# A change to a kernel

A Trainium2 kernel in Tile. Each change is traced through the code before it is run; then its result is given, and at the end why.

## The inputs

From the reference program:

~~~python
D_MODEL = 1024
BATCH = 1
SEQ = 256
DEPTH = 2
GRID_W = 64
CTX_LEN = 256
N_MIXERS = 2
N_ATT_LAYERS = (DEPTH + 1) // 2
N_MLSTM_LAYERS = DEPTH // 2
ATT_HEADS = 8
ATT_KV_HEADS = 2
ATT_GROUP = ATT_HEADS // ATT_KV_HEADS
ATT_HEAD_DIM = D_MODEL // ATT_HEADS
ROPE_PAIRS_PER_AXIS = ATT_HEAD_DIM // 4
ROPE_THETA = 10000.0
Q_BLOCK = 128
MLSTM_HEADS = 4
MLSTM_V_DIM = D_MODEL // MLSTM_HEADS
MLSTM_QK_DIM = MLSTM_V_DIM // 2
MLSTM_CONV_W = 3
MLSTM_CHUNK = 64
D_FF = 2816
N_MOD = 9
DEEPNORM_ALPHA = (2.0 * DEPTH) ** 0.25
DEEPNORM_BETA = (8.0 * DEPTH) ** -0.25
LN_EPS = 1e-5
RMS_EPS = 1e-6
kernel_name = "hybrid_gqa_mlstm_macaron_dit"
_drawn_inputs = setup_inputs
def setup_inputs(seed: int = 0) -> dict:
    key = jax.random.key(seed)
    ks = jax.random.split(key, 24)
    D = D_MODEL
    HQK = MLSTM_HEADS * MLSTM_QK_DIM
    HV = MLSTM_HEADS * MLSTM_V_DIM
    att_cols = (ATT_HEADS + 2 * ATT_KV_HEADS) * ATT_HEAD_DIM
    ml_cols = 2 * HQK + HV + D + 4 * MLSTM_HEADS
    def nrm(k, shape, scale):
        return jax.random.normal(k, shape, jnp.float32) * scale
    forget_b = jnp.linspace(3.0, 6.0, MLSTM_HEADS, dtype=jnp.float32)
    gnoise = nrm(ks[15], (N_MLSTM_LAYERS, 4, MLSTM_HEADS), 0.1)
    gate_b = gnoise + jnp.stack([jnp.zeros_like(forget_b), forget_b, jnp.zeros_like(forget_b), forget_b], axis=0)[None]
    return {
        "x": nrm(ks[0], (BATCH, SEQ, D), 1.0),
        "c": nrm(ks[1], (BATCH, D), 1.0),
        "ctx": nrm(ks[2], (BATCH, CTX_LEN, D), 1.0),
        "c_ctx": nrm(ks[3], (D,), 1.0),
        "ada_w": nrm(ks[4], (DEPTH, D, N_MOD * D), 0.5 * D ** -0.5),
        "ada_b": nrm(ks[5], (DEPTH, N_MOD * D), 0.02),
        "ln_g": 1.0 + nrm(ks[6], (DEPTH, 3, D), 0.02),
        "ln_b": nrm(ks[7], (DEPTH, 3, D), 0.02),
        "ffn_w_in": nrm(ks[8], (DEPTH, 2, D, 2 * D_FF), D ** -0.5),
        "ffn_w_out": nrm(ks[9], (DEPTH, 2, D_FF, D), DEEPNORM_BETA * D_FF ** -0.5),
        "att_w_in": nrm(ks[10], (N_ATT_LAYERS, D, att_cols), D ** -0.5),
        "att_q_gain": 1.0 + nrm(ks[11], (N_ATT_LAYERS, ATT_HEAD_DIM), 0.02),
        "att_k_gain": 1.0 + nrm(ks[12], (N_ATT_LAYERS, ATT_HEAD_DIM), 0.02),
        "att_w_out": nrm(ks[13], (N_ATT_LAYERS, D, D), DEEPNORM_BETA * D ** -0.5),
        "ml_w_in": nrm(ks[14], (N_MLSTM_LAYERS, D, ml_cols), D ** -0.5),
        "ml_gate_b": gate_b.reshape(N_MLSTM_LAYERS, 4 * MLSTM_HEADS),
        "ml_conv_w": nrm(ks[16], (N_MLSTM_LAYERS, MLSTM_CONV_W, 2 * HQK), MLSTM_CONV_W ** -0.5),
        "ml_conv_b": nrm(ks[17], (N_MLSTM_LAYERS, 2 * HQK), 0.02),
        "ml_norm_g": 1.0 + nrm(ks[18], (N_MLSTM_LAYERS, D), 0.02),
        "ml_w_out": nrm(ks[19], (N_MLSTM_LAYERS, D, D), DEEPNORM_BETA * D ** -0.5),
    }
def setup_inputs(seed=0):
    import zlib
    import numpy as np
    out = dict(_drawn_inputs(seed))
    spreads = {}
    factors = {'ctx': 3.983,
     'ada_b': 6.562,
     'att_q_gain': 23.268,
     'att_k_gain': 28.307,
     'ml_conv_b': 8.0,
     'ml_norm_g': 47.761}
    for name, (base, spread) in spreads.items():
        noise = np.random.default_rng([zlib.crc32(name.encode()), seed]).standard_normal(out[name].shape)
        drawn = base * np.exp(spread * noise) if base else spread * noise
        out[name] = __import__('jax').numpy.asarray(drawn.astype(out[name].dtype))
    for name, factor in factors.items():
        out[name] = (out[name] * factor).astype(out[name].dtype)
    return out
~~~

## The kernel

This version passes the check below. Parts that the changes do not touch are left out, as marked.

~~~python
import math
from contextlib import ExitStack
import numpy as np
import concourse.bass as bass
import concourse.tile as tile
from concourse import mybir
F32 = mybir.dt.float32
F32R = mybir.dt.float32r
BF16 = mybir.dt.bfloat16
I32 = mybir.dt.int32
AF = mybir.ActivationFunctionType
ALU = mybir.AluOpType
AX = mybir.AxisListType
PSUM = bass.MemoryType.PSUM
P = 128
D = 1024
ND = D // P
T = 512
TL = 256
LAT = (0, 256)
CTX = (256, 512)
BOTH = (0, 512)
NF = 22
NFH = 11
ALPHA = (2.0 * 2) ** 0.25
LINE = 16
BLOCK = 64
SH = 16
SHM = 48
LN_EPS = 1e-5
RMS_EPS = 1e-6
HEADS = 8
# ... lines 33 to 40 stand in the diff
EIGHTH = (2, 4)
FILLED = {6: (0, 1, 2), 7: (3, 4, 5)}
LEAD = 4
# ... lines 44 to 48 left out
S1B = 5
# ... lines 50 to 61 left out
RAWSTEP = {(0, 7): 'v', (1, 4): 'r'}
RAWX = 1
FAFTER = 2
# ... lines 65 to 70 stand in the diff
LASTK = 6
MLASTSTEP = {(0, 7, 2): 'bmccccccc'}
LEADSTEP = {
# ... lines 74 to 91 left out
V_GAIN = 284
V_N = 320
C_ID = 0
# ... lines 95 to 108 stand in the diff
    def __init__(self, b, chunks, sh=0, seen=None):
        super().__init__(b, chunks, sh)
        self.all = dict([seen.kept]) if seen else {}
    def __call__(self, i, w=P):
        c, o = divmod(i * P, 1024)
        if c not in self.all:
            self.all[c] = self.b.chunk(self.chunks[c], self.sh(c))
        h, l = self.all[c]
        return h[:, o : o + w], l[:, o : o + w]
class Body:
    def __init__(self, ctx, tc, a, out):
        self.tc, self.nc, self.a, self.out = tc, tc.nc, a, out
        self.n = 0
        self.sp = ctx.enter_context(tc.tile_pool(name="sp", bufs=1))
        self.pp = ctx.enter_context(tc.tile_pool(name="pp", bufs=1, space=PSUM))
        self.later, self.running = [], []
        self.fence = {}
        self.fine = False
        self.nraw, self.spare = 0, None
    def t(self, shape, dt=F32, tag=None, bufs=None, pool=None):
        self.n += 1
        kw = {"bufs": bufs} if bufs else {}
        return (pool or self.sp).tile(list(shape), dt, name=f"t{self.n}", tag=tag or f"u{self.n}", **kw)
    def tmp(self, w=512):
        return self.t([P, 512], tag="tmp", bufs=6)[:, :w]
    def small(self, w=16):
        return self.t([P, 16], tag="small", bufs=18)[:, :w]
    def mm(self):
        return self.t([P, 512], tag="mm", bufs=6, pool=self.pp)
    def ps(self):
        return self.t([P, 512], tag="ps", bufs=2, pool=self.pp)
    def raw(self, src):
        self.nraw += 1
        if self.spare and self.nraw % (RAW + 1) == 0:
            r = self.t([P, 1024], tag="rawx", bufs=1, pool=self.spare)
        else:
            r = self.t([P, 1024], tag="raw", bufs=RAW)
        self.nc.sync.dma_start(r, src)
        return r
# ... lines 148 to 158 stand in the diff
        for i in range(n):
            c = slice(i * 1024 // n, (i + 1) * 1024 // n)
            xs, hs, ls = (x, h, l) if n == 1 else (x[:, c], h[:, c], l[:, c])
            self.behind(self.nc.vector.tensor_tensor(out=ls, in0=xs, in1=hs.bitcast(F32), op=ALU.subtract))
    def behind(self, ins):
        last = self.fence.get(ins.ins.engine)
# ... lines 165 to 173 stand in the diff
        mm(out, wh, xl, start=False, stop=False)
        mm(out, wl, xh, start=False, stop=last)
    def x(self, d, g):
        return self.xh[:, d, g[0] : g[1]], self.xl[:, d, g[0] : g[1]]
    def rsqrt(self, v, w, eps, scale=1.0):
# ... lines 179 to 181 left out
    def rsqrt_half(self, x, w, pin=lambda ins: ins):
        V = self.nc.vector
# ... lines 184 to 186 left out
        pin(V.tensor_tensor(out=z, in0=z, in1=x, op=ALU.mult))
        pin(V.scalar_tensor_tensor(u, z, 10.0 / 3.0, z, ALU.subtract, ALU.mult))
        pin(V.scalar_tensor_tensor(y, u, 5.0, y, ALU.add, ALU.mult))
        pin(V.tensor_tensor(out=z, in0=y, in1=y, op=ALU.mult))
        pin(V.scalar_tensor_tensor(z, z, 27.0 / 512.0, x, ALU.mult, ALU.mult))
        pin(V.scalar_tensor_tensor(y, z, 0.5625, y, ALU.subtract, ALU.mult, reverse0=True))
        return y
    def setup(self):
# ... lines 195 to 198 left out
        self.mean1, self.half = col[:, 1:2], col[:, 3:4]
        self.ones, self.mean, self.most = (col[:, i : i + 1].broadcast_to([P, P]) for i in range(3))
        self.h = self.t([P, ND, T])
        self.xh = self.t([P, ND, T + BLOCK], F32R)
        self.xl = self.t([P, ND, T + BLOCK], F32R)
        self.ident = self.t([P, P])
# ... lines 205 to 216 stand in the diff
    def silu(self, pin=lambda ins: ins):
        for v in range(2):
            pin(self.nc.scalar.activation(self.cb[:, v, :], self.cb[:, v, :], AF.Silu))
    def setup_rest(self):
        nc, a = self.nc, self.a
        n = 4 * ND + 2
        first = self.cols[:, LINE : LINE + n]
# ... lines 224 to 227 left out
        self.two = first[0:2, 4 * ND : n]
        one = first[:, 3 * ND : 4 * ND]
        nc.vector.tensor_scalar(one, one, 1.0, None, ALU.add)
    def setup_last(self):
        self.pin(self.nc.sync.dma_start(self.vec, self.a["vec"]))
        self.pin(self.nc.sync.dma_start(self.ident, self.a["const"][:, C_ID : C_ID + P]))
# ... lines 234 to 240 stand in the diff
        nc = self.nc
        to = self.mod[layer, dt // ND][:, v, dt % ND : dt % ND + 1]
        ins = nc.vector.scalar_tensor_tensor(
            self.tmp().bitcast(BF16), r, 1.0, self.cb[:, v, :], ALU.mult, ALU.mult, accum_out=to
# ... lines 245 to 247 left out
    def ada(self, layer, dt, vecs=(0, 1)):
        r = self.ada_load(layer, dt)
        for v in vecs:
            self.ada_dot(r, layer, dt, v)
# ... lines 252 to 257 left out
    def shift_(self, layer, ch, vs=slice(0, 2), ds=slice(0, ND), o=None):
# ... lines 259 to 262 left out
    def scale1(self, layer, ch, vs=slice(0, 2), ds=slice(0, ND), o=None):
# ... lines 264 to 267 left out
    def half_gate(self, layer, ch, n=2):
        o = self.shift_(layer, ch, slice(0, n))
        self.nc.vector.tensor_scalar(o[:, :n], o[:, :n], 0.5, None, ALU.mult)
        return o
# ... lines 272 to 274 left out
    def ln_mod(self, layer, i, mod, n=2):
        V = self.nc.vector
        g, b = self.ln_cols(layer, i)
        ab = self.modv()
        V.tensor_scalar(ab[:, 0], g, ALPHA, None, ALU.mult)
        V.tensor_scalar(ab[:, 1], b, ALPHA, None, ALU.mult)
        ml, ch = mod
        s = self.scale1(ml, ch + 1, slice(0, n))
        sh = self.shift_(ml, ch, slice(0, n))
        gb = [x[:, None, :].broadcast_to([P, n, ND]) for x in (g, b)]
        d = self.modv()
        V.tensor_tensor(out=d[:, :n], in0=s[:, :n], in1=gb[1], op=ALU.mult)
        V.tensor_tensor(out=d[:, :n], in0=d[:, :n], in1=sh[:, :n], op=ALU.add)
        V.tensor_tensor(out=s[:, :n], in0=s[:, :n], in1=gb[0], op=ALU.mult)
        return ab, s, d
    def add_sum(self, g, d):
        t0, t1 = g
        if d == ND - 1 and g == LAT:
            return
        if d == 0:
            self.s1[g] = self.t([P, TL], tag="s1", bufs=S1B)
            return
        s = self.s1[g]
        self.nc.vector.tensor_tensor(out=s, in0=self.h[:, 0, t0:t1] if d == 1 else s, in1=self.h[:, d, t0:t1], op=ALU.add)
    def pin(self, ins):
        return self.tc.keep_in_program_order(ins)
    def advance(self, i):
        if next(self.running[i], self) is self:
            self.running.pop(i)
    def steps(self, text):
        for c in text:
            if c in "bB":
                self.running.append(self.begin(LAT if c == "b" else CTX))
            else:
                self.advance(len(self.running) - 1 if c.isupper() else 0)
    def norm(self, g, coef, keep=True, nxt=True, alone=False):
        nc, V, S = self.nc, self.nc.vector, self.nc.scalar
        mm = lambda *k, **kw: self.pin(nc.tensor.matmul(*k, **kw))
        t0, t1 = g
        w = t1 - t0
        n = w // P
        raw = alone and nxt
# ... lines 317 to 328 left out
        for d in range(ND):
# ... lines 330 to 332 left out
            if raw:
                c = coef()[1][:, v, d : d + 1]
                xh = self.xh[:, d, TL:T]
# ... lines 336 to 339 left out
            if d in (SQA if alone else SQPE):
                sums[d] = q, q
                continue
            eng = nc.gpsimd if d in (POOLA if alone else POOLD) else V
            if eng not in sums:
                sums[eng] = q, None
            else:
                a, s2 = sums[eng]
                s2 = s2 or self.t([P, TL], tag="s1", bufs=S1B)
                eng.tensor_tensor(out=s2, in0=a, in1=q, op=ALU.add)
                sums[eng] = s2, s2
        yield
        var = self.ps()
        last = self.h[:, ND - 1, t0:t1]
        if most:
            for i in range(n):
                mm(var[:, n + i : n + i + 1], cols(last, i), self.mean1, start=True, stop=True)
# ... lines 357 to 360 left out
        pin = self.pin
        if most:
            dl = self.ps()
# ... lines 364 to 372 left out
        dg = self.tmp(w)
        pin(V.tensor_tensor(
            out=dg.rearrange("p (n f) -> p n f", n=n), in0=self.ident[:, None, :].broadcast_to([P, n, P]),
            in1=r[:, :, None].broadcast_to([P, n, P]), op=ALU.mult,
        ))
        if most:
            dls = self.t([P, TL], tag="dl", bufs=1)
            pin(V.tensor_copy(dls, dl[:, :w]))
            eng = [nc.gpsimd if d in (APA if alone else APD) else V for d in range(ND)]
            for d in range(ND):
                if eng[d] is not V:
                    z = self.h[:, d, t0:t1]
                    eng[d].tensor_tensor(out=z, in0=z, in1=dls, op=ALU.subtract)
        yield
        rb = self.ps()
        mm(rb[:, :w], self.ones, dg, start=True, stop=True)
        rs = self.t([P, TL], tag="rs", bufs=2) if keep and nxt else None
        if raw:
            S.copy(rs, rb[:, :w])
            dr = self.t([P, TL], tag="s1", bufs=S1B)
            V.scalar_tensor_tensor(dr, dls, -1.0, rs, ALU.mult, ALU.mult)
            self.raw_norm = rs, dr
        for d in range(ND):
            yield
            z = self.h[:, d, t0:t1]
            if most and eng[d] is V:
                V.tensor_tensor(out=z, in0=z, in1=dls, op=ALU.subtract)
            ab, c, e = coef()
            x = self.tmp(w)
            xh = self.xh[:, d, t0:t1]
# ... lines 403 to 410 left out
    def modulate(self, z, d, g, c, e, eng):
        t0, t1 = g
        x = self.tmp(t1 - t0)
        xh = self.xh[:, d, t0:t1]
        self.nc.scalar.activation(xh, z, AF.Identity, bias=e, scale=c)
        self.nc.scalar.activation(x, z, AF.Identity, bias=e, scale=c)
        eng.tensor_tensor(out=self.xl[:, d, t0:t1], in0=x, in1=xh.bitcast(F32), op=ALU.subtract)
    def residual(self, n, pin=lambda ins: ins):
        for _ in range(min(n, len(self.later))):
            z, a, b, r = self.later.pop(0)
            if b is None:
                self.nc.scalar.activation(z, z, AF.Copy, scale=a)
# ... lines 423 to 435 stand in the diff
            us = []
            for o in (pa, pu):
                c, u = self.small(2), self.tmp(n)
                V.tensor_copy(c, o[:, n : n + 2])
                V.tensor_tensor(out=u, in0=o[:, :n], in1=rs, op=ALU.mult)
                V.scalar_tensor_tensor(u, dr, c[:, 0:1], u, ALU.mult, ALU.add)
                us.append((u, c[:, 1:2]))
            (a, ea), (u, eu) = us
            nc.scalar.activation(sl, a, AF.Silu, bias=ea)
            V.scalar_tensor_tensor(sl, u, eu, sl, ALU.add, ALU.mult)
        else:
# ... lines 447 to 472 stand in the diff
                y = self.mm()
                for i in range(NFH):
                    gh, gl = self.gt[hf * NFH + i]
                    self.mm3(y[:, : t1 - t0], w(d * NFH + i), (gh[:, t0:t1], gl[:, t0:t1]), i == 0, i == NFH - 1)
                    self.steps(steps.get((int(g == CTX), d - (ND - TAIL), i), ""))
                for gg in groups:
# ... lines 479 to 484 left out
            w_in, w_out = self.a["ffn_in"][li], self.a["ffn_out"][li]
            stream = lambda j: Stream(self, [w_in[2 * j + i] for i in range(2)])
            for hf in range(2):
                js = list(range(hf * NFH, (hf + 1) * NFH))[0 if hf else done :]
                if hf == 0 and not start:
                    first = js[:LEAD]
                    ws = {j: Keep(self, [w_in[2 * j + i] for i in range(2)], SH) for j in first}
                    assert len(self.running) == 1
                    k0, k1 = range(ND // 2), range(ND // 2, ND)
                    for j in first[:-1]:
                        unit_in(j, ws[j], LAT, LEADSTEP[li])
                    j = first[-1]
                    ps = unit_in(j, ws[j], LAT, ks=k0)
                    assert not self.running
                    pc = unit_in(first[0], ws[first[0]], CTX, ks=k0)
                    ws[j](ND)
                    unit_in(first[0], ws[first[0]], CTX, ks=k1, ps=pc)
# ... lines 502 to 512 stand in the diff
                    call("in", j)
# ... lines 514 to 520 stand in the diff
                    call("out", hf, d)
                if body < ND:
                    w = Keep(self, w.chunks, SH, w)
                    self.fine = True
                    for g in groups:
# ... lines 526 to 531 stand in the diff
        w_in = a["ffn_in"][layer * 2 + 1]
        with self.tc.tile_pool(name="ffnl", bufs=1) as gp:
            t = lambda shape, dt=F32, **k: self.t(shape, dt, pool=gp, **k)
            self.gp, self.gt, self.gw, self.gn = gp, {}, TL, NF
            self.spare = gp
# ... lines 537 to 549 stand in the diff
            for j, p in enumerate(ps):
                if j == RAWX:
                    self.steps(8 * "x")
                self.ffn_g(j, *p, LAT, True)
            assert not self.running
            row, old = t([P, D]), t([P, 2, D])
# ... lines 556 to 583 left out
            ws = {}
# ... lines 585 to 608 left out
            for tt in range(2):
# ... lines 610 to 614 left out
                at = lambda i, c: self.h[:, 4 * i : 4 * i + 4, TL:T][:, c.start // TL : c.stop // TL, :]
# ... lines 616 to 637 left out
    def mix_unit(self, gate, groups, d, w, g, base, ks, total, steps={}):
        t0, t1 = g
# ... lines 640 to 644 left out
    def mix_sum(self, gate, groups, d, y, g, total):
        V = self.nc.vector
        t0, t1 = g
# ... lines 648 to 654 left out
    def token_product(self, o, ws, w, tt, step=lambda k: None, ks=range(ND)):
        c = slice(tt * P, (tt + 1) * P)
        mm = self.nc.tensor.matmul
# ... lines 658 to 663 left out
    def attention(self, gate, side):
        nc, V, S, a = self.nc, self.nc.vector, self.nc.scalar, self.a
        with self.tc.tile_pool(name="att", bufs=1) as gp:
# ... lines 667 to 676 left out
            def part(blk, tt, step=lambda k: None, ks=range(ND)):
                if blk not in ws:
                    ws[blk] = Keep(self, [a["att_in"][blk, i] for i in range(2)], SHM)
                if blk % 2 == 0 and ks[0] == 0:
                    acc[blk // 2, tt] = self.mm()
                o = acc[blk // 2, tt]
                self.token_product(o[:, blk % 2 * TL : (blk % 2 + 1) * TL], ws[blk], TL, tt, step, ks)
# ... lines 684 to 786 left out
            wait, kept, qs = [], [], {}
            def turns(n, most=2):
                for _ in range(most):
                    if wait and wait[0][0] <= n:
                        wait.pop(0)[1]()
# ... lines 792 to 817 left out
            w0, w1 = (Keep(self, [w_out[h * 4 + i] for i in range(4)], lambda c, h=h: SH if h or c == 3 else 0) for h in range(2))
# ... lines 819 to 828 left out
            def rest(n):
# ... lines 830 to 834 left out
                if n in TURNAT:
                    wait.pop(TURNAT[n])[1]()
# ... lines 837 to 869 left out
    def mlstm(self, gate, side):
        nc, V, S, a = self.nc, self.nc.vector, self.nc.scalar, self.a
        with self.tc.tile_pool(name="ml", bufs=1) as gp:
            t = lambda shape, dt=F32, **k: self.t(shape, dt, pool=gp, **k)
            raw = self.tmp(4 * P)
            nc.sync.dma_start(raw, a["const"][:, C_MASK : C_MASK + 4 * P])
            mask, unit, two = t([P, 2, P], F32R), t([P, P], F32R), t([P, 64], F32R)
# ... lines 877 to 885 left out
            def product(w, i, g, o=None, step=lambda k: None):
                o = self.mm() if o is None else o
                c = slice(0, TL) if g == LAT else slice(*g)
                for k in range(ND):
                    self.mm3(o[:, c], w(i * ND + k), self.x(k, g), k == 0, k == ND - 1)
                    step(k)
                return o
# ... lines 893 to 912 left out
            for n, (ws, i, to) in enumerate(jobs):
# ... lines 914 to 919 left out
                if n == MH:
                    rows = [t([P, 2, TL], k[1], tag=k[0], bufs=2) for k in (("ewc", F32), ("pch", F32R), ("pcl", F32R)) for _ in range(2)]
                    rows = [(x if x.dtype == F32 else x.bitcast(F32)).rearrange("p n f -> p (n f)") for x in rows]
                    gs = rows.pop(0)
                    S.activation(gs, o, AF.Identity, bias=self.vec[:, V_GATEB : V_GATEB + 1], scale=1.0)
                    columns = self.gate_rows(gs, t, *rows)
                else:
# ... lines 927 to 932 stand in the diff
            def values(blk, tt):
                o = self.mm()
# ... lines 935 to 939 left out
                if blk and tt != 2:
                    while wait:
                        l, o2, h = wait.pop(0)
                        V.tensor_tensor(out=l, in0=o2, in1=h.bitcast(F32), op=ALU.subtract)
            for n, (blk, tt) in enumerate(((0, 2), (0, 3), (0, 0), (0, 1), (1, 2), (1, 3))):
# ... lines 945 to 949 left out
                    w_o(0)
                if n == 1:
# ... lines 952 to 957 stand in the diff
                    for s in range(4):
                        nc.tensor.matmul(
                            st[s // 2][:, (s % 2) * TL : (s % 2 + 1) * TL], kT[:, hd, s * P : (s + 1) * P], qT[:, hd, :],
# ... lines 961 to 963 left out
                st = self.st
# ... lines 965 to 979 left out
                for s in range(2):
                    ks = slice(dr, 4, 2) if s == dr else slice(3 * s, 3 * s + 1)
# ... lines 982 to 989 left out
            def outer(hd, dr, pw, hs):
                row = dr * 32 + hd
                for tt in range(2):
                    o = self.mm()
                    ks = [2, 3] + ([0, 1][: tt + 1] if dr == 0 else [0, 1][tt:])
# ... lines 995 to 1031 left out
            for n in range(len(units) + 3):
# ... lines 1033 to 1038 left out
                if 1 <= n <= len(units):
                    hd, dr = units[n - 1]
                    outer(hd, dr, pws[n - 1], hss[hd])
                for i in [i for i in range(ND) if OAT[i] == n]:
                    o = product(w_o, i, LAT)
                    S.activation(sg[:, i, :], o[:, :TL], AF.Tanh, scale=0.5)
                    nc.gpsimd.tensor_scalar(sg[:, i, :], sg[:, i, :], 0.5, 0.5, ALU.mult, ALU.add)
# ... lines 1046 to 1051 stand in the diff
            w = Keep(self, [a["ml_out"][i] for i in range(ND)], SH)
            assert not self.later
            ys = [self.mm() for _ in range(MLU)]
            for ks in (range(ND - 2), range(ND - 2, ND)):
# ... lines 1056 to 1065 left out
        nc, V, S = self.nc, self.nc.vector, self.nc.scalar
# ... lines 1067 to 1081 left out
        V.tensor_tensor(out=kd[:, TL:T], in0=gs[0:64, TL:T], in1=sm[:, TL:T], op=ALU.add)
        V.tensor_tensor(out=kd[:, 0:TL], in0=gs[0:64, 0:TL], in1=sm[:, 0:TL], op=ALU.subtract)
# ... lines 1084 to 1086 left out
        V.tensor_tensor(out=m1[F], in0=sm[F, TL : TL + 1], in1=lf[F, TL : TL + 1], op=ALU.add)
        V.tensor_tensor(out=m1[B], in0=sm[B, T - 1 : T], in1=lf[B, T - 1 : T], op=ALU.add)
        V.tensor_tensor(out=m0, in0=m0, in1=m1, op=ALU.max)
# ... lines 1090 to 1094 left out
        V.tensor_tensor(out=em, in0=sm[:, 0:TL], in1=cm, op=ALU.add)
        S.activation(em, em, AF.Exp, scale=-1.0)
        self.cm = t([P, TL], F32R)
        S.copy(self.cm[0:64], cm)
        V.tensor_tensor(out=self.cm[64:P], in0=cm, in1=self.cm[0:64].bitcast(F32), op=ALU.subtract)
# ... lines 1100 to 1107 left out
def start(b):
    nc, pin = b.nc, b.pin
    V, S = nc.vector, nc.scalar
    mm = lambda *k, **kw: pin(nc.tensor.matmul(*k, **kw))
    dma = lambda *k: pin(nc.sync.dma_start(*k))
    acc = [b.mm() for _ in range(6)] + [b.ps()]
    dots = b.ps()
    ec = b.cols[:, BLOCK:].rearrange("p (d c v) -> p d c v", d=ND, c=2)
    raws, blocks, ws, rows, xs = {}, {}, {}, {}, {}
# ... lines 1117 to 1156 left out
        pin(V.tensor_tensor(out=ec[:, d, chs], in0=x[:, chs], in1=b.b01[:, d, chs, None].broadcast_to([P, n, 2]), op=ALU.add))
# ... lines 1158 to 1165 left out
    def modulated(d):
        jobs = []
        for v, g in enumerate((LAT, CTX)):
            z, x, xh = b.h[:, d, g[0] : g[1]], b.tmp(TL), b.xh[:, d, g[0] : g[1]]
            jobs.append((z, x, xh, ec[:, d, 0, v : v + 1], ec[:, d, 1, v : v + 1], b.xl[:, d, g[0] : g[1]]))
            b.later.append((z, ALPHA, None, None))
        for i in range(2):
            for v, (z, x, xh, e, c, _) in enumerate(jobs):
# ... lines 1174 to 1176 left out
                else:
                    last = pin(S.activation(o, z, AF.Identity, bias=e, scale=c))
# ... lines 1179 to 1181 left out
        return pin(V.tensor_tensor(out=l, in0=x, in1=h.bitcast(F32), op=ALU.subtract))
# ... lines 1183 to 1202 left out
    for _ in range(WARM):
# ... lines 1204 to 1211 left out
    for d in range(ND):
# ... lines 1213 to 1226 left out
        for x in xs[d]:
            last = low(*x)
# ... lines 1229 to 1243 left out
    b.fence[last.ins.engine] = last
    for j in range(NSTART):
        b.ffn_g(j, *(acc + [dots])[2 * j : 2 * j + 2], BOTH)
def emit(ctx, tc, a, out):
    b = Body(ctx, tc, a, out)
# ... lines 1249 to 1261 stand in the diff
            if key not in made:
# ... lines 1263 to 1295 stand in the diff
    f = lambda n: np.asarray(inputs[n])
    A = {}
    xt = np.concatenate([f("x")[0], f("ctx")[0]], axis=0).T
    A["xt"] = xt.reshape(ND, P, T).transpose(1, 0, 2)
    A["c2"] = np.stack([f("c")[0], f("c_ctx")])
    w = f("ada_w")[0, :, : 2 * D].reshape(ND, P, 2, ND, P)
    part = lambda d, chs: w[:, :, list(chs), d].reshape(len(chs), -1, P, len(chs) * P).transpose(0, 2, 1, 3).reshape(-1, P, 1024)
    A["ada_p"] = np.stack([np.resize(part(d, chs), (2, P, 1024)) for d, chs in PEDOT.items()])
    A["ada_w"] = f("ada_w").transpose(0, 2, 1).reshape(2, 72, P, D)
    c2t = A["c2"].reshape(2, ND, P).transpose(2, 1, 0)
# ... lines 1306 to 1313 stand in the diff
    A["ffn_last"] = f("ffn_w_out")[1, 1].reshape(NF, P, D)
    A["ln_row"] = np.stack([f("ln_g")[1, 2], f("ln_b")[1, 2]]).reshape(2, 4, TL)
    cols = lambda x: x.reshape(-1, P).T
    vec = np.zeros((P, V_N), np.float32)
# ... lines 1318 to 1338 left out
    for r0, s0 in ((0, 0), (32, 8), (64, 4), (96, 12)):
# ... lines 1340 to 1343 left out
    for r0, s0 in ((0, 0), (32, 8), (64, 4), (96, 12)):
# ... lines 1345 to 1355 left out
    tab = np.stack([np.stack([cos, cos], axis=1), np.stack([sin, -sin], axis=1)])
    const[:, C_ROPE : C_ROPE + 2 * TL] = tab.reshape(2, TL, P).transpose(2, 0, 1).reshape(P, 2 * TL)
    A["const"] = const
    return A
def kernel(**inputs):
# ... lines 1361 to 1367 stand in the diff
        arrays[f"in_{name}"] = x
        a[name] = nc.dram_tensor(f"in_{name}", x.shape, mybir.dt.from_np(x.dtype), kind="ExternalInput").ap()
    out = nc.dram_tensor("out_0_dram", _OUT, F32, kind="ExternalOutput").ap()
    with _tile.TileContext(nc) as tc, ExitStack() as ctx:
# ... lines 1372 to 1375 left out
~~~

## The check

Each version is built for the chip and then run in the instruction-level simulator with its race detector on. The run must end, and the outputs must be finite and agree with the reference within bounds. A version can fail by a data race, a semaphore race, a deadlock, NaN or inf, wrong values, a read of memory that it has not written, or a refusal by the build. The simulator fills memory that was never written with NaN and refuses most reads of bytes that still belong to an earlier tile. Tile gives a tile its slot at its first write; tiles of one tag take their slots in the order in which the code first writes them, while other ready work may be reordered; a deadlock over slots is found when the kernel is built.

## Change 1, to the kernel above

~~~diff
--- before.py
+++ after.py
@@ -33,8 +33,8 @@
 MH = 4
 QK_SCALE = 128.0 ** -0.5
 BIG = 1.0e30
-RAW = 3
-WB = 7
+RAW = 5
+WB = 6
 NSTART = 4
 PEDOT = {0: (0, 1), 1: (0, 1), 2: (1,), 3: (1,), 5: (1,)}
 WARM = 5
@@ -65,6 +65,17 @@
 LAG = 2
 TURNAT = {3: 0, 5: 1, 9: 1, 12: 0}
 QAHEAD = 1
+FIRST = 6
+GONE = 7
+FLIP = 56
+OUTADD = (2, 5, 8)
+DOTS = {
+    1: {**{("in", j): 2 for j in (6, 8, 10, 12, 15, 18, 21)}, **{("out", 0, d): 2 for d in range(6)},
+        ("out", 0, 6): 4, ("out", 0, 7): 4, **{("out", 1, d): 2 for d in range(3)}, ("out", 1, 3): 4},
+    2: {**{("in", j): 2 for j in (6, 8, 10, 12, 15, 18, 21)}, **{("out", 0, d): 2 for d in range(6)},
+        ("out", 0, 6): 4, ("out", 0, 7): 4, **{("out", 1, d): 2 for d in range(3)}, ("out", 1, 3): 4},
+    "ml": {**{("key", n): 1 for n in range(5)}, **{("val", n): 1 for n in range(6)}, **{("unit", n): 1 for n in range(9)}, ("unit", 9): 2, ("unit", 10): 2},
+}
 TAILSTEP = {(0, 3, 1): 'bmccccccc', (1, 0, 2): 'c', (1, 0, 6): 'v', (1, 1, 7): 'rxxxxxxxx'}
 MTAILSTEP = {(0, 7, 0): 'bmccccccc', (1, 0, 3): 'c', (1, 1, 0): 'v', (1, 6, 0): 'r', (1, 7, 2): 'xxxxxxxx'}
 LASTROW = 9
@@ -95,14 +106,16 @@
 C_MASK = 128
 C_ROPE = C_MASK + 2 * TL
 C_N = C_ROPE + 4 * P
+def part_k(part, k):
+    return part * ND + k
 class Stream:
-    def __init__(self, b, chunks, sh=0):
-        self.b, self.chunks, self.kept = b, chunks, (None, None)
+    def __init__(self, b, chunks, sh=0, added=()):
+        self.b, self.chunks, self.kept, self.added = b, chunks, (None, None), added
         self.sh = sh if callable(sh) else lambda c: sh
     def __call__(self, i, w=P):
         c, o = divmod(i * P, 1024)
         if self.kept[0] != c:
-            self.kept = (c, self.b.chunk(self.chunks[c], self.sh(c)))
+            self.kept = (c, self.b.chunk(self.chunks[c], self.sh(c), c in self.added))
         h, l = self.kept[1]
         return h[:, o : o + w], l[:, o : o + w]
 class Keep(Stream):
@@ -148,11 +161,18 @@
     def pair(self, dt=F32R, sh=0, n=1024):
         w = self.t([P, 2 * 1024 + BLOCK], dt, tag="w", bufs=WB)
         return [w[:, i * 1024 + sh : i * 1024 + sh + n] for i in range(2)]
-    def chunk(self, src, sh=0):
+    def chunk(self, src, sh=0, added=False):
         r = self.raw(src)
         h, l = self.pair(sh=sh)
-        self.split(r, h, l)
+        if added:
+            self.split_added(r, h, l, src)
+        else:
+            self.split(r, h, l)
         return h, l
+    def split_added(self, x, h, l, src=None):
+        self.nc.scalar.copy(h, x)
+        self.nc.scalar.activation(l, x, AF.Copy, scale=-1.0)
+        self.nc.gpsimd.dma_start(l, x if src is None else src, accum_op=ALU.add)
     def split(self, x, h, l):
         self.behind(self.nc.scalar.copy(h, x))
         n = 1 if x.shape[-1] != 1024 else FINE if self.fine else FINE0
@@ -165,9 +185,9 @@
         if last is not None:
             edge = mybir.DependencyInfo(mybir.DependencyClass.NoSync, mybir.DependencyReason.DATA)
             self.tc.add_manual_dep(ins.ins, last.ins.name, edge, reason="behind the start")
-    def mm3(self, out, w, x, first, last, pin=False):
+    def mm3(self, out, w, x, first, last, pin=False, group=True):
         (wh, wl), (xh, xl) = w, x
-        mm = self.nc.tensor.matmul
+        mm = lambda *k, **kw: self.nc.tensor.matmul(*k, skip_group_check=not group, **kw)
         ins = mm(out, wh, xh, start=first, stop=False)
         if pin:
             self.pin(ins)
@@ -205,12 +225,8 @@
         self.vec = self.t([P, V_N])
         self.mod = {}
         self.s1 = {}
-    def silu_c(self):
-        pool = ExitStack()
-        self.n += 1
-        p = pool.enter_context(self.tc.tile_pool(name=f"cp{self.n}", bufs=1, side="right"))
-        self.cb = self.t([P, 2, D], pool=p)
-        return pool
+        self.cb = self.t([P, 2, D])
+        self.adas = None
     def silu_load(self, pin=lambda ins: ins):
         for v in range(2):
             pin(self.nc.sync.dma_start(self.cb[:, v, :], self.a["c2"][v : v + 1, :].broadcast_to([P, D])))
@@ -234,7 +250,10 @@
     def ada_load(self, layer, dt):
         if (layer, dt // ND) not in self.mod:
             self.mod[layer, dt // ND] = self.t([P, 2, ND])
-        r = self.t([P, 1024], tag="ada", bufs=2, pool=self.gp)
+        if self.adas:
+            r = self.t([P, 1024], tag="ada", bufs=2, pool=self.adas)
+        else:
+            r = self.t([P, 1024], tag="raw", bufs=RAW)
         self.nc.sync.dma_start(r, self.a["ada_w"][layer, dt])
         return r
     def ada_dot(self, r, layer, dt, v, pin=True):
@@ -423,13 +442,23 @@
             else:
                 pin(self.nc.vector.scalar_tensor_tensor(z, z, a, r, ALU.mult, ALU.mult))
                 self.nc.scalar.activation(z, z, AF.Identity, bias=b)
+    def gtiles(self, j):
+        if j not in self.gt:
+            n, i = self.gw, j % NFH - GONE
+            if self.gn == NF or i < 0:
+                bufs = NF if self.gn == NF else GONE
+                self.gt[j] = tuple(self.t([P, n], F32R, tag=k, bufs=bufs, pool=self.gp) for k in ("gh", "gl"))
+            else:
+                assert i % 2 == 0
+                x = self.t([P, 4 * n], F32R, tag=f"g{i}", bufs=1, pool=self.gp)
+                for m in range(2):
+                    self.gt[j + m] = tuple(x[:, (2 * m + k) * n : (2 * m + k + 1) * n] for k in range(2))
+        return self.gt[j]
     def ffn_g(self, j, pa, pu, g, raw=False):
         nc, V = self.nc, self.nc.vector
         t0, t1 = g
         n = t1 - t0
-        if j not in self.gt:
-            self.gt[j] = tuple(self.t([P, self.gw], F32R, tag=k, bufs=self.gn, pool=self.gp) for k in ("gh", "gl"))
-        gh, gl = self.gt[j]
+        gh, gl = self.gtiles(j)
         sl = self.tmp(n)
         if raw:
             rs, dr = self.raw_norm
@@ -447,26 +476,118 @@
             nc.scalar.activation(sl, pa[:, :n], AF.Silu)
             V.tensor_tensor(out=sl, in0=sl, in1=pu[:, :n], op=ALU.mult)
         self.split(sl, gh[:, t0:t1], gl[:, t0:t1])
-    def ffn(self, layer, s, gate, groups, side, start=None):
+    def fast_operands(self, st):
+        n = ND // 2 * TL
+        x = self.t([P, 6 * n + FLIP], F32R, pool=st)
+        at = [i * n + (FLIP if i > 3 else 0) for i in range(6)]
+        self.slots = [x[:, a : a + n].rearrange("p (k f) -> p k f", f=TL) for a in at]
+        self.made = [self.slots[i : i + 2] for i in (0, 2, 4)]
+    def fast_sums(self):
+        V = self.nc.vector
+        lo, up = slice(0, ND // 2), slice(ND // 2, ND)
+        k = lambda x, i: x[:, i * 1024 : (i + 1) * 1024].rearrange("p (k f) -> p k f", f=TL)
+        x2, x1 = (self.t([P, 2048], tag=f"g{i}", bufs=1, pool=self.gp) for i in (0, 2))
+        t3, t2, t1, t4 = k(x2, 0), k(x2, 1), k(x1, 0), k(x1, 1)
+        add = lambda o, x, y, op=ALU.add: V.tensor_tensor(out=o, in0=x, in1=y, op=op)
+        less = lambda o, x, y: V.scalar_tensor_tensor(o, x, -1.0, y, ALU.mult, ALU.subtract)
+        def whole(o, ks, g):
+            add(o, self.xh[:, ks, g[0] : g[1]].bitcast(F32), self.xl[:, ks, g[0] : g[1]].bitcast(F32))
+        whole(t1, lo, LAT)
+        whole(t3, lo, CTX)
+        add(t1, t1, t3, ALU.subtract)
+        whole(t4, up, CTX)
+        add(t3, t4, t3, ALU.subtract)
+        less(t2, t1, t4)
+        whole(t4, up, LAT)
+        less(t4, t2, t4)
+        self.split(t3, *self.made[1])
+        self.split(t2, *self.made[0])
+        self.kept = t1, t4
+    def fast_last(self):
+        t1, t4 = self.kept
+        self.split(t1, *(x[:, : ND // 2, TL:T] for x in (self.xh, self.xl)))
+        self.split(t4, *self.made[2])
+    def fast_in(self, j, w_in, first):
+        nc, V, S = self.nc, self.nc.vector, self.nc.scalar
+        half = 4 * P
+        r0, r1 = (self.raw(w_in[2 * j + i]) for i in range(2))
+        part = lambda x, i: x[:, i * half : (i + 1) * half]
+        (a11, a12), (a21, a22) = ([part(r, i) for i in range(2)] for r in (r0, r1))
+        w0, w1, w2, w3 = self.pair(sh=SH), self.pair(sh=SH), self.pair(sh=SH, n=half), self.pair(sh=SH)
+        add = lambda o, x: V.tensor_tensor(out=o, in0=o, in1=x, op=ALU.add)
+        self.split_added(r0, *w0, w_in[2 * j])
+        add(a11, a21)
+        add(a21, a22)
+        self.split(r1, *w1)
+        add(a22, a11)
+        add(a12, a22)
+        self.split(a22, *w2)
+        self.split(r0, *w3)
+        w = {n: [part(x, i) for x in p] for n, p, i in (
+            ("a11", w0, 0), ("a12", w0, 1), ("s1", w1, 0), ("a22", w1, 1), ("s2", w2, 0), ("s3", w3, 0), ("s4", w3, 1),
+        )}
+        of = lambda k0, g: lambda k: self.x(k0 + k, g)
+        made = lambda i: lambda k: [x[:, k, :] for x in self.made[i]]
+        def product(o, name, x, first, last):
+            for k in range(ND // 2):
+                c = slice(k * P, (k + 1) * P)
+                self.mm3(o, [y[:, c] for y in w[name]], x(k), first and k == 0, last and k == ND // 2 - 1, group=False)
+        x, yv, z = self.mm()[:, :TL], self.mm(), self.mm()[:, :TL]
+        y, v = yv[:, :TL], yv[:, TL:]
+        a, u = self.tmp(), self.tmp()
+        def pv():
+            product(v, "s1", of(0, CTX), True, False)
+            S.copy(u[:, TL:], v)
+        def px():
+            product(x, "s2", made(0), False, False)
+            S.copy(a[:, TL:], x)
+        def pz():
+            product(z, "a22", made(2), True, True)
+            S.copy(u[:, :TL], z)
+        product(x, "a11", of(0, LAT), True, False)
+        S.copy(a[:, :TL], x)
+        product(y, "a12", of(ND // 2, LAT), True, True)
+        for f in (px, pz, pv) if first else (pv, px, pz):
+            f()
+        product(v, "s4", of(ND // 2, CTX), False, True)
+        V.tensor_tensor(out=a, in0=a, in1=yv, op=ALU.add)
+        S.activation(a, a, AF.Silu)
+        product(x, "s3", made(1), False, True)
+        u2 = u.rearrange("p (n f) -> p n f", n=2)
+        V.scalar_tensor_tensor(u2, x[:, None, :].broadcast_to([P, 2, TL]), -1.0, u2, ALU.mult, ALU.subtract)
+        V.tensor_tensor(out=a, in0=a, in1=u, op=ALU.mult)
+        self.split(a, *self.gtiles(j))
+    def ffn(self, layer, s, gate, groups, side, start=None, fast=False):
         nc, V = self.nc, self.nc.vector
         li = layer * 2 + s
         allg = BOTH
         call = lambda *k: side.get(k, lambda: None)()
         with self.tc.tile_pool(name=f"ffn{li}", bufs=1) as gp:
             self.gp, self.gt, self.gw, self.gn = gp, {}, T, NFH
+            self.adas = None if fast else gp
+            if fast:
+                self.fast_operands(gp)
             done = 0
             if start:
                 start(self)
                 done = NSTART
-            def unit_in(j, w, g, steps={}, ks=range(ND), ps=None):
+            def unit_in(j, w, g, steps={}, ks=range(ND), ps=None, late=None):
                 n = g[1] - g[0]
                 pa, pu = ps or (self.mm(), self.mm())
-                for k in ks:
-                    for part, o in ((0, pa), (1, pu)):
-                        self.mm3(o[:, :n], w(k * 2 + part), self.x(k, g), k == 0, k == ND - 1)
-                    self.steps(steps.get((j, k), ""))
+                o = pa, pu
+                if g == BOTH:
+                    for part in range(2):
+                        for k in ks:
+                            self.mm3(o[part], w(part_k(part, k)), self.x(k, g), k == 0, k == ND - 1)
+                else:
+                    for k in ks:
+                        for part in range(2):
+                            self.mm3(o[part][:, :n], w(part_k(part, k)), self.x(k, g), k == 0, k == ND - 1)
+                        self.steps(steps.get((j, k), ""))
                 if ks[-1] < ND - 1:
                     return pa, pu
+                if late:
+                    late()
                 self.ffn_g(j, pa, pu, g)
             def unit_out(hf, d, w, g, steps={}):
                 t0, t1 = g
@@ -502,11 +623,16 @@
                     unit_in(j, ws[j], LAT, ks=k1, ps=ps)
                     for j in first[1:]:
                         unit_in(j, ws[j], CTX)
+                        if fast and j == first[1]:
+                            self.fast_sums()
                     for j in first:
                         call("in", j)
                     js = js[LEAD:]
                 for j in js:
-                    unit_in(j, stream(j), allg)
+                    if fast and j >= FIRST:
+                        self.fast_in(j, w_in, j == FIRST)
+                    else:
+                        unit_in(j, stream(j), allg, late=self.fast_last if fast and j == FIRST - 1 else None)
                     assert not self.running
                     if j >= LEAD + FAFTER:
                         self.fine = False
@@ -514,7 +640,7 @@
                     self.residual(2, self.pin)
                 if not hf:
                     self.residual(len(self.later))
-                w = Stream(self, [w_out[hf * NFH + i] for i in range(NFH)])
+                w = Stream(self, [w_out[hf * NFH + i] for i in range(NFH)], added=OUTADD if fast else ())
                 body = ND - TAIL if hf else ND
                 for d in range(body):
                     unit_out(hf, d, w, allg)
@@ -526,6 +652,7 @@
                         for d in range(body, ND):
                             unit_out(hf, d, w, g, TAILSTEP)
                     self.steps('B')
+        self.adas = None
     def ffn_last(self, layer, gate):
         nc, V, S, a = self.nc, self.nc.vector, self.nc.scalar, self.a
         pin = self.pin
@@ -537,13 +664,13 @@
             rows = [self.h[:, 4 * i : 4 * i + 4, TL:T] for i in range(2)]
             for i in range(2):
                 nc.sync.dma_start(rows[i], a["ln_row"][i : i + 1].broadcast_to([P, 4, TL]))
-            stream = lambda j: Stream(self, [w_in[2 * j + i] for i in range(2)], SH)
+            stream = lambda j: Keep(self, [w_in[2 * j + i] for i in range(2)], SH)
             def unit_in(j, g, steps={}):
                 n = g[1] - g[0]
                 w, pa, pu = stream(j), self.mm(), self.mm()
                 for k in range(ND):
                     for part, o in ((0, pa), (1, pu)):
-                        self.mm3(o[:, :n], w(k * 2 + part), self.x(k, g), k == 0, k == ND - 1)
+                        self.mm3(o[:, :n], w(part_k(part, k)), self.x(k, g), k == 0, k == ND - 1)
                     self.steps(steps.get((j, k), ""))
                 return pa, pu
             ps = [unit_in(j, (TL, T + 2), RAWSTEP) for j in range(RAWU)]
@@ -927,6 +1054,7 @@
                     conv(o, 2, MH + i, kT[:, i, :])
                 if i >= MH - 2:
                     w_v[0]((i - MH + 2) * ND)
+                self.some(DOTS["ml"].get(("key", n - MH), 0))
             del w, w_q, w_g, ws, jobs
             wait = []
             w_o = Keep(self, [a["ml_o"][i] for i in range(ND)], SH)
@@ -952,6 +1080,7 @@
                     columns()
                 elif n > 1:
                     self.residual(2, self.pin)
+                self.some(DOTS["ml"].get(("val", n), 0))
             def inner(hd, dr):
                 if dr == 0:
                     st = [self.mm() for _ in range(2)]
@@ -1046,6 +1175,7 @@
                 if n >= 3 and n % 2:
                     hd = (n - 3) // 2
                     gated(hd, hss[hd])
+                self.some(DOTS["ml"].get(("unit", n), 0))
             for d in range(ND):
                 self.split(sg[:, d, :], self.xh[:, d, 0:TL], self.xl[:, d, 0:TL])
             g = gate()
@@ -1249,13 +1379,9 @@
     nc, V, S = b.nc, b.nc.vector, b.nc.scalar
     b.setup()
     b.setup_rest()
-    cpool = b.silu_c()
     both2 = (0, 1)
-    queue = [
-        [(0, p, both2) for p in range(16, 72)],
-        [(1, p, both2) for p in range(40)],
-        [(1, p, (0,)) for p in range(40, 72)],
-    ]
+    queue = [(0, p, both2) for p in range(16, 72)]
+    later = [(1, p, both2) for p in range(40)] + [(1, p, (0,)) for p in range(40, 72)]
     made = {}
     def once(key, f):
         def get():
@@ -1263,33 +1389,34 @@
                 made[key] = f()
             return made[key]
         return get
-    def side(key, coef, keep=(True, True), nxt=True, ada=(), alone=False):
+    def side(key, coef, keep=(True, True), nxt=True, alone=False, dots={}):
         def pop():
-            for _ in range(3 if len(ada) > 40 else 2):
-                if ada:
-                    b.ada(*ada.pop(0))
+            for _ in range(3 if len(queue) > 40 else 2):
+                if queue:
+                    b.ada(*queue.pop(0))
+        def some(n):
+            while n > 0 and later:
+                n -= len(later[0][2])
+                b.ada(*later.pop(0))
+            return later
+        b.some = some
         get = once(key, coef)
         b.begin = lambda g: b.norm(g, get, keep[0 if g == LAT else 1], nxt, alone)
         s = {}
         for j in range(NF):
-            s["in", j] = pop
+            s["in", j] = (lambda j=j: some(dots.get(("in", j), 0))) if dots else pop
         for d in range(ND):
-            s["out", 0, d] = pop
+            s["out", 0, d] = (lambda d=d: some(dots.get(("out", 0, d), 0))) if dots else pop
+            s["out", 1, d] = lambda d=d: some(dots.get(("out", 1, d), 0))
         return s
     both = (LAT, CTX)
-    b.ffn(0, 0, once("g0", lambda: b.half_gate(0, 2)), both, side("n0", lambda: b.ln_mod(0, 0, (0, 3)), ada=queue[0]), start)
-    assert not queue[0]
-    cpool.close()
+    b.ffn(0, 0, once("g0", lambda: b.half_gate(0, 2)), both, side("n0", lambda: b.ln_mod(0, 0, (0, 3))), start)
+    assert not queue
     b.attention(lambda: b.shift_(0, 5), side("n1", lambda: b.ln_mod(0, 1, (0, 6))))
-    cpool = b.silu_c()
-    b.silu_load()
-    b.silu()
-    b.ffn(0, 1, once("g1", lambda: b.half_gate(0, 8)), both, side("n2", lambda: b.ln_mod(0, 2, (1, 0)), ada=queue[1]))
-    assert not queue[1]
-    b.ffn(1, 0, once("g2", lambda: b.half_gate(1, 2)), both, side("n3", lambda: b.ln_mod(1, 0, (1, 3)), (True, False), ada=queue[2]))
-    assert not queue[2]
-    cpool.close()
+    b.ffn(0, 1, once("g1", lambda: b.half_gate(0, 8)), both, side("n2", lambda: b.ln_mod(0, 2, (1, 0)), dots=DOTS[1]), fast=True)
+    b.ffn(1, 0, once("g2", lambda: b.half_gate(1, 2)), both, side("n3", lambda: b.ln_mod(1, 0, (1, 3)), (True, False), dots=DOTS[2]), fast=True)
     b.mlstm(lambda: b.shift_(1, 5, slice(0, 1)), side("n4", lambda: b.ln_mod(1, 1, (1, 6), 1), alone=True))
+    assert not later, len(later)
     b.ffn_last(1, once("g3", lambda: b.half_gate(1, 8, 1)))
 _OUT = (2, P, D)
 def _layout(inputs):
@@ -1306,8 +1433,7 @@
     bias = f("ada_b")[0, : 2 * D].reshape(2 * ND, P).T
     A["first"] = np.concatenate([c2t.reshape(P, 2 * ND), bias, np.eye(P, 2, dtype=np.float32)], axis=1)
     w = f("ffn_w_in").reshape(4, ND, P, 2, NF, P).transpose(0, 4, 2, 1, 3, 5)
-    w_in = w.reshape(4, NF, P, 2, 1024).transpose(0, 1, 3, 2, 4).reshape(4, 2 * NF, P, 1024).copy()
-    A["ffn_in"] = w_in
+    A["ffn_in"] = w.transpose(0, 1, 4, 2, 3, 5).reshape(4, 2 * NF, P, 1024)
     A["start_in"] = w[0, :NSTART].transpose(2, 1, 0, 3, 4).reshape(ND, P, 1024)
     w = f("ffn_w_out").reshape(4, 2, NFH, P, ND, P).transpose(0, 1, 4, 2, 3, 5)
     A["ffn_out"] = w.reshape(4, 2 * NFH, 8, P, P).transpose(0, 1, 3, 2, 4).reshape(4, 2 * NFH, P, 1024)
@@ -1361,7 +1487,7 @@
     import concourse.bacc as _bacc
     import concourse.tile as _tile
     from concourse.bass_utils import run_bass_kernel_spmd as _run
-    nc = _bacc.Bacc("TRN2", target_bir_lowering=False, num_devices=1)
+    nc = _bacc.Bacc("TRN2", target_bir_lowering=False, num_devices=1, dynamic_dma_scratch_size=512)
     arrays, a = {}, {}
     for name, x in _layout(inputs).items():
         x = np.ascontiguousarray(x)
~~~

### Trace

1. The hunks in order.
   - `RAW` goes 3 to 5 and `WB` 7 to 6 (tags `raw`, `w`). `FIRST`, `GONE`, `FLIP`, `OUTADD`, `DOTS` are new.
   - `part_k` is new. `Stream` gains `added`.
   - `chunk` may call `split_added` (ScalarE, then an accumulating gpsimd DMA into `l`). `mm3` gains `group`.
   - `self.cb` becomes a permanent tile. `ada` tiles come from `self.adas` or tag `raw`.
   - `gtiles`, `fast_operands`, `fast_sums`, `fast_last` and `fast_in` are new. They touch tags `gh`, `gl`, `g0`, `g2`, `mm`, `w`, `raw`.
   - `unit_in` indexes weights by `part_k(part, k)`, and its BOTH branch puts `part` outside `k`.
   - `ffn_last` uses `Keep`. `mlstm` calls `self.some`. `emit` has a new queue.
   - `_layout` reorders `ffn_in`. The DMA scratch size becomes 512.

2. Layout. The array `w` has axes (4, NF, P, ND, part, P), and `transpose(0, 1, 4, 2, 3, 5)` makes chunk 2j+part hold eight k blocks. `part_k(1, 3)` is 11, so `divmod(1408, 1024)` gives chunk 1, offset 384, which is k = 3 of part 1. `start_in` still takes the untransposed `w`. Indices agree.

3. Does the alternating `part` loop thrash a `Stream`? In BOTH the part loop is outside, so each chunk is fetched once. In `ffn_last` the k loop alternates, but `Keep` holds both chunks. No refetch.

4. Algebra of `fast_in`. r0 is the gate (A11, A12) and r1 the up part (A21, A22).
   - The adds give s3 = A11+A21, s1 = A21+A22, s2 = A11+A21+A22, s4 = A12+s2. `self.split(r1, *w1)` comes before a22 changes, so "a22" is still A22.
   - Inputs: t1 = B11−B12, t3 = B22−B12, t2 = −t1−B22, t4 = −t2−B21.
   - Winograd's form with the second weight row negated gives C12 = P1 + s2·t2 + s1·t1 + s4·B22. That is `a[TL:]` plus the final `v`.
   - For the up part, C21 = −x − z and C22 = −x − s1·t1. These are what the last `scalar_tensor_tensor` computes, since u holds z and then v.
   Values are right.

5. Banks. `y` and `v` share one bank. `v` starts with start=True, which clears the bank's bits without clearing data (the Trainium skill's "PSUM — Partial Sum Buffer"). `y` is finished by then (`a12`, True, True), and `v`'s later s4 product finds its own bits set. `x` has its own tile. This closes.

6. `split_added`: h is x rounded to F32R, l is −x rounded, which is −h, and the DMA adds the DRAM source, leaving x − h. It reads DRAM rather than r0, so the in-place adds on r0 do not disturb it. Accumulation is issued from gpsimd, as "DMA: Bandwidth & Descriptors" requires. Each byte of l is named once.

7. `g0` and `g2`: `fast_sums` takes [P, 2048] of each, and `gtiles` at j = 7 and 9 takes 4·512 = 2048 of each. The earlier tiles' last reads are the splits, the last of them in `fast_last` at j = 5. Slots come free.

8. Tag `w` in the lead block, whose order of units the diff leaves alone while both `WB` and the indexing it relies on change. The code is `first = js[:LEAD]` with `LEAD = 4`, so first = 0, 1, 2, 3, each a `Keep` of two chunks. One chunk is one `w` tile (`chunk` calls `pair` once). Both chunks of each unit are read again in the CTX pass.
   - Units 0, 1 and 2 in LAT: at k = 0, `part_k(0,0)` = 0 and `part_k(1,0)` = 8, so both chunks are fetched. That takes tiles 1 to 6, filling all six slots of `WB = 6`.
   - Unit 3, `ps = unit_in(j, ws[j], LAT, ks=k0)`: at k = 0 part 0 it asks for tile 7, then for tile 8 for part 1.

9. Question: does any of the six slots free before tile 7 is written? Tile 1 is unit 0's chunk 0. Its readers are unit 0's LAT matmuls, then `pc = unit_in(first[0], ws[first[0]], CTX, ks=k0)` and the k1 call after it. Tiles 3 to 6 belong to units 1 and 2, whose CTX reads come in `for j in first[1:]`, later still. Every slot therefore waits for a CTX matmul that the code places after unit 3's first LAT matmuls.

10. Could the scheduler pull unit 0's CTX matmuls ahead? Their outputs are new `mm` tiles, `ps or (self.mm(), self.mm())`. Tiles of one tag are first written in code order, so `pc`'s pair cannot be written before `ps`'s pair. The first write of `ps`'s `pa` is the matmul that reads tile 7. The circle is:
    - tile 7 needs the slot of tile 1;
    - tile 1 is released by the CTX matmuls of unit 0;
    - those write `mm` tiles that come after unit 3's `mm` tiles;
    - unit 3's first `mm` write needs tile 7.
    Free `mm` slots do not help, because the order within the tag is what holds.

11. The count against the passing version: its index `k * 2 + part` kept k 0..3 of both parts in chunk 0. Unit 3's k0 half thus needed one tile, the seventh, and `WB` was 7. The eighth came from `ws[j](ND)` after `pc` had finished with unit 0's chunk 0. That fits exactly. The new version needs eight tiles before any CTX read and has six, so the circle does not depend on timing.

12. Is the block reached? The condition is `hf == 0 and not start`. `ffn(0, 1, ..., fast=True)` and `ffn(1, 0, ..., fast=True)` pass no `start`, and `done` is 0. Both enter it, and nothing in `fast` skips it before `j >= FIRST`.

13. Remaining places. `cb` adds 8 KiB permanently where a right-side pool held 8 KiB; `raw` grows 8 KiB and `w` shrinks 8.25 KiB. `fast_operands` adds 24,800 bytes, but the `ada` pair of 8 KiB leaves the pool. The full total cannot be formed. The smaller DMA scratch's effect on the accumulating DMAs is not something the Trainium skill settles. `DOTS`: each of tables 1 and 2 sums to 14 + 12 + 8 + 6 + 4 = 44, and "ml" to 5 + 6 + 9 + 4 = 24. The total of 112 equals `later`'s 80 + 32, so `assert not later` holds.

14. Weighing. Arithmetic, layout, banks and dot counts hold. The lead block of `ffn(0, 1)` cannot obtain its seventh `w` tile on any schedule, and that is found when the kernel is built. A space refusal is only possible and cannot be shown from the printed lines. The forecast is a deadlock over slots of tag `w`, closed through the order of tag `mm`.

Verdict before the run: it deadlocks (chance of passing: 6 in 100).

### Result

The version deadlocked.

~~~text
DeadlockException: Deadlock detected!
Tile t984_5752 (needed by I-5753, InstTensorCopy from kernel.py::177) is waiting for a slot of tag 'w' of pool 'sp' (bufs=6); all of that tag's slots are held by t930_5443, t932_5454, t950_5550, t952_5561, t959_5623, t961_5634.
Tile t1017_6166 (needed by I-6167, InstDMACopy from kernel.py::159) is waiting for a slot of tag 'raw' of pool 'sp' (bufs=5); all of that tag's slots are held by t1006_6057, t1008_6089, t1015_6134, t983_5750, t985_5761.
If the tiles on a line above must be live at the same time, raise bufs= for their tag or give some of them another tag.
  line 1497, in kernel: with _tile.TileContext(nc) as tc, ExitStack() as ctx:
~~~

## Trying a fix

Steps 8 to 11 found this fault. The message's waiting t984 is unit 3's first `w` tile; t930 and t932, t950 and t952, t959 and t961 are the pairs of units 0 to 2, all six of `bufs=6`. The `raw` line follows from its five holders, t983 and t985 among them, unread behind it.

~~~diff
--- before.py
+++ after.py
@@ -609,17 +609,11 @@
                 js = list(range(hf * NFH, (hf + 1) * NFH))[0 if hf else done :]
                 if hf == 0 and not start:
-                    first = js[:LEAD]
+                    first = js[: WB // 2]
                     ws = {j: Keep(self, [w_in[2 * j + i] for i in range(2)], SH) for j in first}
                     assert len(self.running) == 1
-                    k0, k1 = range(ND // 2), range(ND // 2, ND)
-                    for j in first[:-1]:
+                    for j in first:
                         unit_in(j, ws[j], LAT, LEADSTEP[li])
-                    j = first[-1]
-                    ps = unit_in(j, ws[j], LAT, ks=k0)
                     assert not self.running
-                    pc = unit_in(first[0], ws[first[0]], CTX, ks=k0)
-                    ws[j](ND)
-                    unit_in(first[0], ws[first[0]], CTX, ks=k1, ps=pc)
-                    unit_in(j, ws[j], LAT, ks=k1, ps=ps)
+                    unit_in(first[0], ws[first[0]], CTX)
                     for j in first[1:]:
                         unit_in(j, ws[j], CTX)
@@ -628,5 +622,5 @@
                     for j in first:
                         call("in", j)
-                    js = js[LEAD:]
+                    js = js[len(first) :]
                 for j in js:
                     if fast and j >= FIRST:
~~~

Three kept units take exactly the six `w` slots, and unit 0's CTX pass now comes before any seventh tile. Units 0 to 2 keep every `LEADSTEP` call, so the assertion on `self.running` still holds; unit 3 streams over both groups like unit 4. No space is added. The risk is a later fault that this one hid: `mlstm` with six `w` slots in lines left out, the sums of `fast_in`, or the accumulating DMAs with the scratch of 512. Chance of passing: 77 in 100.

The patched version passed the check.

The run confirms that the lead block builds once three units fill the six `w` slots, and that no second fault lay behind it; the patched version was not run on a chip. The patch cures the fault for the check. It gives up the overlap in which unit 3's first LAT half stood before unit 0's CTX pass. Unit 3 now streams over both groups. `RAW`, `WB` and the fast path stay as the change set them.

## Why change 1 failed

The deciding rule is in the checker's statement: tiles of one tag are first written in code order. A free `mm` slot therefore could not let unit 0's CTX matmuls pass unit 3's pair, and those matmuls were what would release a `w` slot. Before the change, the index `k * 2 + part` kept unit 3's k0 half in one chunk, and `WB = 7` had a slot for it.

On a chip. The build stops while the instructions are being ordered, so no program exists and nothing reaches a chip.

The trace in hindsight. Steps 8 to 10 decided it, and the message bears them out. Step 11 rightly recounted the old index, where one more tile sufficed.

The recounts in steps 3, 4 and 13 hold: 24,800 bytes for `fast_operands`, 44 + 44 + 24 = 112 dots, 80 + 32 = 112 in `later`, and the algebra of `fast_in`.

The patched version leaves that algebra, the accumulating DMAs, the scratch size of 512 and every pool as the change made them, and it passes. Step 13's two doubts, the space total and the scratch size, are therefore settled for this check. Step 2 on `start_in` rests partly on left-out lines of `start`, and the run agrees with it.

To carry over. When a change reorders how weights are packed into chunks or lowers a tag's slot count, recount the tiles each kept unit needs before the first release. Check too whether the releasing matmuls write a tag whose order places them behind the waiting one.
